# A change to a kernel

A Trainium2 kernel in raw Bass. Each change is traced through the code before it is run; then its result is given, and at the end why.

## The inputs

From the reference program:

~~~python
D_MODEL = 1024
BATCH = 1
SEQ = 512
DEPTH = 2
RET_HEADS = 4
RET_QK_DIM = D_MODEL // RET_HEADS
RET_V_DIM = 2 * RET_QK_DIM
RET_QK_W = RET_HEADS * RET_QK_DIM
RET_V_W = RET_HEADS * RET_V_DIM
RET_CHUNK = 128
ROPE_BASE = 10000.0
SB_HEADS = 16
SB_DIM = 64
SB_W = SB_HEADS * SB_DIM
SB_BLOCK = 128
D_FF = 4 * D_MODEL
N_MOD = 6
EPS = 1e-6
GN_EPS = 1e-5
IN_SPLITS = (RET_QK_W, RET_QK_W, RET_V_W, RET_V_W, SB_W, SB_W, SB_W, D_MODEL, D_MODEL)
IN_W = sum(IN_SPLITS)
kernel_name = "hybrid_retention_stickbreaking_gated_block"
_drawn_inputs = setup_inputs
def setup_inputs(seed: int = 0) -> dict:
    key = jax.random.key(seed)
    ks = jax.random.split(key, 16)
    f32 = jnp.float32
    def w(k, shape, fan_in):
        return jax.random.normal(k, shape, f32) * (fan_in ** -0.5)
    def gain(k, shape):
        return 1.0 + 0.02 * jax.random.normal(k, shape, f32)
    return {
        "x": jax.random.normal(ks[0], (BATCH, SEQ, D_MODEL), f32),
        "c": jax.random.normal(ks[1], (BATCH, D_MODEL), f32),
        "norm_mix_g": gain(ks[2], (DEPTH, D_MODEL)),
        "w_in": w(ks[3], (DEPTH, D_MODEL, IN_W), D_MODEL),
        "w_ret_out": w(ks[4], (DEPTH, RET_V_W, D_MODEL), RET_V_W),
        "w_sb_out": w(ks[5], (DEPTH, SB_W, D_MODEL), SB_W),
        "w_mix_out": w(ks[6], (DEPTH, D_MODEL, D_MODEL), D_MODEL),
        "norm_mlp_g": gain(ks[7], (DEPTH, D_MODEL)),
        "w_up": w(ks[8], (DEPTH, D_MODEL, D_FF), D_MODEL),
        "w_down": w(ks[9], (DEPTH, D_FF, D_MODEL), D_FF),
        "w_ada": w(ks[10], (DEPTH, D_MODEL, N_MOD * D_MODEL), D_MODEL),
        "b_ada": 0.02 * jax.random.normal(ks[11], (DEPTH, N_MOD * D_MODEL), f32),
        "final_g": gain(ks[12], (D_MODEL,)),
    }
def setup_inputs(seed=0):
    import zlib
    import numpy as np
    out = dict(_drawn_inputs(seed))
    spreads = {}
    factors = {'norm_mix_g': 3.283, 'norm_mlp_g': 2.876, 'final_g': 2.878}
    for name, (base, spread) in spreads.items():
        noise = np.random.default_rng([zlib.crc32(name.encode()), seed]).standard_normal(out[name].shape)
        drawn = base * np.exp(spread * noise) if base else spread * noise
        out[name] = __import__('jax').numpy.asarray(drawn.astype(out[name].dtype))
    for name, factor in factors.items():
        out[name] = (out[name] * factor).astype(out[name].dtype)
    return out
~~~

## The kernel

This version passes the check below. Parts that the changes do not touch are left out, as marked.

~~~python
import math
from contextlib import ExitStack
import numpy as np
import concourse.bass as bass
from concourse import mybir
P = 128
D = 1024
OUT_ORDER = [(t + 2 * pair, half) for pair in range(2) for half in range(2) for t in range(2)]
SEQ = 512
DEPTH = 2
KT = D // P
TB = SEQ // P
UNIT = 256
IN_W = 11264
RET_HEADS, RET_QK, RET_V = 4, 256, 512
SB_HEADS, SB_DIM = 16, 64
SB_GROUPS = SB_HEADS * SB_DIM // UNIT
D_FF = 4096
QUARTERS = D_FF // D
# ... lines 20 to 24 left out
RET_LOOPS = RET_HEADS // 2
RET_PAIRS = 8
SB_FIRST = RET_LOOPS * RET_PAIRS * 2
# ... lines 28 to 30 left out
SB_OUT = GB_LAST + 1
MIX = SB_OUT + 4
MLP = MIX + 4
LAYER_UNITS = MLP + 8 * QUARTERS
LAYER_PAIRS = LAYER_UNITS // 2
UNITS = DEPTH * LAYER_UNITS
# ... lines 37 to 39 left out
LANE = P // LANES
ADA_UNITS = MODS * D // UNIT
ADA_BATCH = 4
ADA_LOOP = 3 * ADA_BATCH
assert ADA_LOOP * RET_LOOPS == ADA_UNITS and ADA_FIRST == 2 * ADA_BATCH
ADA_CREDIT = 2
# ... lines 46 to 52 stand in the diff
V_AT, P_AT = 2048, 6144
HALF = SEQ // 2
# ... lines 55 to 60 stand in the diff
    def mark(self, ins):
        ins.then_inc(self.sem, 1)
        self.count += 1
    def settle(self):
        self.eng.wait_ge(self.sem, self.base + self.count)
    def link(self, ins):
        self.mark(ins)
        self.settle()
def hybrid_trunk(nc, x, c, norm_mix_g, w_in, w_ret_out, w_sb_out, w_mix_out, norm_mlp_g,
# ... lines 70 to 72 left out
    ds = bass.ds
    EXP_LN = "natural_log_exp_and_others"
    ctx = ExitStack()
    with ctx:
        def sb(name, shape, dt=f32):
            return ctx.enter_context(nc.sbuf_tensor(name, shape, dt))
        def sem(name):
            return ctx.enter_context(nc.semaphore(name))
        x_T = sb("x_T", [P, KT, SEQ])
        h_hi = sb("h_hi", [P, KT, SEQ], f32r)
        h_lo = sb("h_lo", [P, KT, SEQ], f32r)
# ... lines 84 to 88 left out
        w_raw = sb("w_raw", [P, 2, KT, UNIT])
        w_hi = sb("w_hi", [P, 4, KT, P], f32r)
        w_lo = sb("w_lo", [P, 4, KT, P], f32r)
# ... lines 92 to 95 left out
        v_hi = nc.alloc_sbuf_tensor_at("v_hi", [P, TB, RET_V], f32r, offset=work_base + 4 * V_AT)
# ... lines 97 to 104 left out
        before = sb("before", [P, P + 1])
# ... lines 106 to 114 left out
        def part(at, *shape):
            n = math.prod(shape)
            assert at + n <= WORK
            v = work[:, at:at + n]
            if len(shape) == 2:
                v = v.rearrange("p (a b) -> p a b", a=shape[0])
            if len(shape) == 3:
                v = v.rearrange("p (a b c) -> p a b c", a=shape[0], b=shape[1])
            return v
# ... lines 124 to 130 left out
        x_tok = ya[:, :, :].rearrange("p a b -> p (a b)").rearrange("p (t d) -> p t d", t=TB)
        qk = part(0, 4, SEQ)
        qk_hi = y_hi[:, 4:8, :]
        v_lo = y_lo[:, 4:8, :]
        g_ret = part(4096, TB, SEQ)
        p_ret = part(P_AT, CAUSAL)
# ... lines 137 to 142 stand in the diff
        mean_diff = sb("mean_diff", [P, TB])
        ret_rstd = sb("ret_rstd", [P, TB])
        decay_t = sb("decay_t", [P, SEQ])
        ada_rows = sb("ada_rows", [P, UNIT])
        v_next, v_sb = (part(at, TB, UNIT) for at in (0, 5120))
        terms = part(6144, 2, CAUSAL)
# ... lines 149 to 156 left out
        proj = ctx.enter_context(nc.psum_tensor("proj", [P, 2, SEQ], f32))
        att = ctx.enter_context(nc.psum_tensor("att", [P, 6, SEQ], f32))
# ... lines 159 to 162 left out
        def rstd_of(t):
            return att[:, t, 0:HALF]
        def scaled(g):
            return att[:, 2 + g % 2, 0:HALF]
        def tail_late(j):
            return att[:, TAIL_BANKS[j], 0:HALF]
        def turned_out(t, half):
            return proj[:, half, :] if t == 0 else att[:, (2, 4, 0)[t - 1] + half, :]
# ... lines 171 to 176 stand in the diff
            return OFF[TB - 1 - i]
        def row_wid(i):
            return P * (i + 1)
        def scores_of(a):
            return att_flat[:, 3 * a * SEQ:3 * a * SEQ + CAUSAL]
        rows_in, consts_in = sem("rows_in"), sem("consts_in")
        x_in, out_stored = sem("x_in"), sem("out_stored")
        first_in = [sem(f"first_in{i}") for i in range(FIRST_PAIRS)]
        ada_in = [sem("ada_in0"), sem("ada_in1")]
        ada_summed, ada_added, ada_copied = sem("ada_summed"), sem("ada_added"), sem("ada_copied")
        ada_turned, ada_taken = sem("ada_turned"), sem("ada_taken")
        rows_done, rows_copied = sem("rows_done"), sem("rows_copied")
        first_turned, first_taken = sem("first_turned"), sem("first_taken")
        decay_in, rope_in = sem("decay_in"), sem("rope_in")
        raw_in = [sem("raw_in0"), sem("raw_in1")]
        consts_made, vecs_turned, vecs_ready = sem("consts_made"), sem("vecs_turned"), sem("vecs_ready")
# ... lines 193 to 198 stand in the diff
        x_normed, h_half, h_ready = sem("x_normed"), sem("h_half"), sem("h_ready")
        tail_done, tail_added = sem("tail_done"), sem("tail_added")
        qk_rotated, qk_half, qk_ready = sem("qk_rotated"), sem("qk_half"), sem("qk_ready")
        scores_done, probs_ready, ret_done = sem("scores_done"), sem("probs_ready"), sem("ret_done")
        v_half, probs_made, probs_half = sem("v_half"), sem("probs_made"), sem("probs_half")
        moments_ready, ret_rstd_ready, ret_normed = (
            sem("moments_ready"), sem("ret_rstd_ready"), sem("ret_normed"))
        ret_turned, ret_gated, sig_ready = sem("ret_turned"), sem("ret_gated"), sem("sig_ready")
        z_done, log_ready, logits_ready = sem("z_done"), sem("log_ready"), sem("logits_ready")
        weights_exp, weights_turned, weights_ready = sem("weights_exp"), sem("weights_turned"), sem("weights_ready")
        sb_done, sb_half, sb_ready = sem("sb_done"), sem("sb_half"), sem("sb_ready")
        k_half, q_half, v_now = sem("k_half"), sem("q_half"), sem("v_now")
        gate_used, merged_sum, merged_half, merged_ready = (
            sem("gate_used"), sem("merged_sum"), sem("merged_half"), sem("merged_ready"))
        u_ready, u_half, u_split = sem("u_ready"), sem("u_half"), sem("u_split")
        y_turned, y_stored, y_stored_dve = (
            sem("y_turned"), sem("y_stored"), sem("y_stored_dve"))
        dve_own, act_own = sem("dve_own"), sem("act_own")
# ... lines 217 to 222 left out
        def _(sp):
            bias_rows = b_ada.rearrange("l (n p) -> (l n) p", p=P)
            sp.dma_start(rows[0:bias_rows.shape[0], :], bias_rows).then_inc(rows_in, 16)
            sp.dma_start(x_tok, x.rearrange("b (t p) d -> p (b t) d", p=P)).then_inc(x_in, 16)
            def load_ada(layer, i, k):
                if k < ADA_BATCH:
                    src = wada_v[:, ds(layer, 1), :, ds((ADA_FIRST + k) * UNIT + i * (ADA_LOOP * UNIT), UNIT)]
                else:
                    src = wada_v[:, ds((layer + i) % DEPTH, 1), :, ds((i + 1) % RET_LOOPS * (ADA_LOOP * UNIT) + (k - ADA_BATCH) * UNIT, UNIT)]
                sp.wait_ge(ada_summed, ADA_STEPS * layer + ADA_LOOP * i + k - 1 + ADA_CREDIT)
# ... lines 233 to 239 stand in the diff
                    col = part_of * D + i * UNIT
                    sp.dma_start(first_raw[i][:, :, part_of * UNIT:(part_of + 1) * UNIT],
                                 wada_v[:, 0:1, :, col:col + UNIT].rearrange("p l k n -> p (l k) n")).then_inc(first_in[i], 16)
                if i == 0:
                    load(0, 0, win_v[:, 0:1, :, RQ:RQ + UNIT])
            load(0, 1, win_v[:, 0:1, :, RK:RK + UNIT])
            for layer in range(DEPTH):
# ... lines 247 to 283 left out
            for t in range(TB):
                sp.wait_ge(y_stored_dve if t % 2 == 0 else y_stored, 2 * (t // 2 + 1))
                sp.dma_start(out[0, t * P:(t + 1) * P, :], x_tok[:, t, :]).then_inc(out_stored, 16)
            sp.wait_ge(out_stored, 16 * TB)
        @block.gpsimd
        def _(pool):
# ... lines 290 to 298 left out
                               base=0, pattern=[[1, P]], channel_multiplier=-1).then_inc(consts_made, 1)
            pool.affine_select(out=before[:, :], in_=before[:, :], compare_op=ALU.is_gt, fill=0.0,
                               base=0, pattern=[[-1, P + 1]], channel_multiplier=1).then_inc(consts_made, 1)
            pool.memset(lane_c[:, :], 0.0).then_inc(consts_made, 1)
            pool.wait_ge(consts_made, 9)
# ... lines 304 to 317 stand in the diff
            act.dma_start(decay_t[0:8, 0:P], c.rearrange("b (n p) -> (b n) p", p=P)).then_inc(consts_in, 16)
            act.dma_start(decay_t[8:24, 0:P], norm_mix_g.rearrange("l (n p) -> (l n) p", p=P)).then_inc(consts_in, 16)
            act.dma_start(decay_t[24:40, 0:P], norm_mlp_g.rearrange("l (n p) -> (l n) p", p=P)).then_inc(consts_in, 16)
            act.dma_start(decay_t[40:48, 0:P], final_g.rearrange("(n p) -> n p", p=P)).then_inc(consts_in, 16)
            act.wait_ge(vecs_ready, 1)
# ... lines 323 to 331 left out
            for k in range(KT):
                if k % 2:
                    act.wait_ge(x_turned, k + 1)
                    act.activation(x_T[:, k, :], att[:, k % 6, :], ACT.Copy).then_inc(x_ready, 1)
# ... lines 336 to 338 left out
                square(0, k, at_layer)
            def split_weights(pair, unit, j, part_of=None):
                s = unit % 2
                if part_of != 1:
                    act.wait_ge(raw_in[s], 16 * (pair + unit // 2 + 1))
# ... lines 344 to 350 stand in the diff
                act.wait_ge(bank_free[half], 2 * pair + unit + 2)
            def root(n, t):
                rstd = rstd_of(t)
                act.wait_ge(ms_done, 2 * n + t + 1)
                own.link(act.activation(rstd, rstd, ACT.Ln, bias=eps_c[:, :]))
                act.activation(rstd, rstd, ACT.Exp, scale=-0.5).then_inc(rstd_ready, 1)
            def copy_rows(i):
                act.wait_ge(rows_done, i + 1)
                act.activation(row_sum[:, i % 2, :], att[:, 4 + i % 2, :], ACT.Copy).then_inc(rows_copied, 1)
            def first_root():
                act.wait_ge(ms_done, 2)
                own.link(act.activation(att[:, 0, :], att[:, 0, :], ACT.Ln, bias=eps_c[:, :]))
                act.activation(att[:, 0, :], att[:, 0, :], ACT.Exp, scale=-0.5).then_inc(rstd_ready, 2)
# ... lines 364 to 368 left out
            def high_half(n, g):
# ... lines 370 to 373 left out
                act.activation(h_hi[:, k, HALVES[t]], scaled(g), ACT.Identity,
                               bias=n_shift[:, ds(KT * n + k, 1)]).then_inc(h_half, 1)
# ... lines 376 to 397 left out
            def copy_ada(layer, i, batch):
                act.wait_ge(ada_added, 6 * layer + 3 * i + batch + 1)
                act.activation(ada_rows[:, :], att[:, ADA_BANK, 0:UNIT], ACT.Copy).then_inc(ada_copied, 1)
            def sigmoid(dst, src):
                ins = act.activation(dst, src, ACT.Sigmoid)
                act.preload_act_table_set(EXP_LN)
                return ins
            for layer in range(DEPTH):
                first = layer * LAYER_PAIRS
                if layer == 0:
# ... lines 408 to 415 left out
                    act.dma_start(rope_t, rope).then_inc(rope_in, 16)
                    for j in range(2):
                        split_weights(0, 1, j)
                        first_high(KT - 2 + j)
                for i in range(RET_LOOPS):
                    pair = first + RET_PAIRS * i
# ... lines 422 to 449 stand in the diff
                                           ACT.Copy).then_inc(probs_half, 1)
                        for n in range(4):
                            if n == 2:
                                act.preload_act_table_set(EXP_LN)
                                act.wait_ge(moments_ready, head + 1)
                                own.link(act.activation(ret_rstd[:, :], moments[:, :, 1], ACT.Ln, bias=gn_eps_c[:, :],
# ... lines 456 to 460 left out
                            act.activation(g_ret[:, n, :], proj[:, half, :], ACT.Sigmoid).then_inc(sig_ready, 1)
# ... lines 462 to 469 left out
                def store_k(pair, unit, half):
                    products(pair, unit, half)
                    act.activation(k_hi[:, half, :], proj[:, half, :], ACT.Copy).then_inc(k_half, 1)
# ... lines 473 to 477 left out
                def store_v(pair, unit, half, to=v_next):
                    products(pair, unit, half)
                    act.activation(to[:, 2 * half:2 * half + 2, :],
                                   proj[:, half, :].rearrange("p (a n) -> p a n", a=2),
                                   ACT.Copy).then_inc(bank_free[half], 1)
                def gate(pair, unit, half, dst, done):
                    products(pair, unit, half)
                    sigmoid(dst, proj[:, half, :]).then_inc(done, 1)
# ... lines 486 to 495 left out
                def head_pair_out(n, tile):
                    act.wait_ge(sb_done, n + 1)
                    act.activation(y_hi[:, tile, :], att[:, SB_OUT_BANK:SB_OUT_BANK + 1, :], ACT.Copy).then_inc(sb_half, 1)
# ... lines 499 to 510 left out
                def group(pair, g, at, last):
                    n = 8 * layer + 2 * g
                    logs(n)
                    for half in range(2):
                        act.wait_ge(gate_used, 8 * layer + 2 * g + half + 1)
                        products(pair, at, half)
                        act.activation(gate_t, proj[:, half, :], ACT.Sigmoid).then_inc(bank_free[half], 1)
# ... lines 518 to 536 left out
                    if last:
                        products(pair, at + 2, 0)
                        act.activation(sg[:, 2, :], proj[:, 0, :], ACT.Sigmoid).then_inc(bank_free[0], 1)
                        split_weights(pair, at + 4, 0)
                        products(pair, at + 2, 1)
                        act.activation(sg[:, 3, :], proj[:, 1, :], ACT.Sigmoid).then_inc(bank_free[1], 1)
# ... lines 543 to 563 left out
                for m in range(4):
                    for half in range(2):
                        act.wait_ge(merged_sum, KT * layer + 2 * m + half + 1)
                        act.activation(h_hi[:, 2 * m + half, :], merged_t[:, half, :], ACT.Copy).then_inc(merged_half, 1)
# ... lines 568 to 575 left out
                if layer < DEPTH - 1:
                    act.dma_start(rope_t, rope).then_inc(rope_in, 16)
                def up(pair, f):
                    for m in range(4):
                        for half in range(2):
                            k = 2 * m + half
                            products(pair, MLP + m, half)
                            act.activation(relu_t[:, half, :], proj[:, half, :], ACT.Relu).then_inc(bank_free[half], 1)
                            act.wait_ge(u_ready, KT * (4 * layer + f) + k + 1)
                            act.activation(y_hi[:, k, :], u_t[:, half, :], ACT.Copy).then_inc(u_half, 1)
# ... lines 586 to 606 left out
            for n, (t, half) in enumerate(OUT_ORDER):
                if n % 2 == 1:
                    act.wait_ge(y_turned, n + 1)
                    act.activation(x_tok[:, t, SEQ * half:SEQ * (half + 1)], turned_out(t, half), ACT.Copy).then_inc(y_stored, 1)
        @block.tensor
        def _(pe):
# ... lines 613 to 642 left out
                last.then_inc(first_turned, 1)
            def first_mean_square():
                pe.wait_ge(sq_used, 8)
                pe.matmul(att[:, 0, :], ones[:, :], at_layer[1], start=True, stop=False)
                pe.wait_ge(squared, 10)
                pe.matmul(att[:, 0, :], ones[:, :], at_layer[0][:, 1, :], start=False, stop=True).then_inc(ms_done, 2)
# ... lines 649 to 655 stand in the diff
                            pe.wait_ge(h_ready, 2 * (k + 1))
                        for m, (w, a) in enumerate(((w_hi, h_hi), (w_hi, h_lo), (w_lo, h_hi))):
                            last = pe.matmul(proj[:, j, :], w[:, j, k, :], a[:, k, :],
                                             start=k == 0 and m == 0, stop=k == KT - 1 and m == 2)
                    if ks[-1] == KT - 1:
                        last.then_inc(proj_done, 1)
# ... lines 662 to 685 left out
            def turn_ada(layer, i, batch):
                pe.wait_ge(ada_copied, 6 * layer + 3 * i + batch + 1)
                for j in range(2):
                    last = pe.transpose(att[:, ADA_BANK, UNIT + P * j:UNIT + P * (j + 1)],
                                        ada_rows[:, P * j:P * (j + 1)], ident[:, :])
                last.then_inc(ada_turned, 1)
            def unit_turning_ada(layer, i, pair, unit):
                half_unit(pair, unit, 0, h_hi, h_lo)
                add_ada(layer, i, 2)
                half_unit(pair, unit, 1, h_hi, h_lo)
# ... lines 696 to 702 stand in the diff
                        tile_ready(k)
                    if between and k == KT // 2:
                        between()
                    for n, (w, a) in enumerate(((w_hi, hi), (w_hi, lo), (w_lo, hi))):
                        last = pe.matmul(proj[:, j, :], w[:, slot, k, :], a[:, k, :],
                                         start=k == 0 and n == 0, stop=k == KT - 1 and n == 2)
                last.then_inc(proj_done, 1)
# ... lines 710 to 735 stand in the diff
                    for k in range(KT):
                        for n, (w, a) in enumerate(((w_hi, h_hi), (w_lo, h_hi), (w_hi, h_lo))):
                            last = pe.matmul(
                                proj[:, t // 2, UNIT * (t % 2):UNIT * (t % 2 + 1)].rearrange("p (a n) -> p a n", a=2),
                                a[:, k, t * P:(t + 1) * P], w[:, slot:slot + 2, k, :],
                                start=k == 0 and n == 0, stop=k == KT - 1 and n == 2)
                    if t % 2:
                        last.then_inc(proj_done, 1)
            def mean_square(n, t, buffers):
                pe.wait_ge(sq_used, 8 * n + 7 + t)
                pe.matmul(rstd_of(t), ones[:, :], buffers[1][:, HALVES[t]], start=True, stop=False)
                pe.wait_ge(squared, 10 * n + 8 + 2 * t)
                pe.matmul(rstd_of(t), ones[:, :], buffers[0][:, 1, HALVES[t]], start=False, stop=True).then_inc(ms_done, 1)
            def tail_unit(n, pair, unit, hi, lo, buffers):
                for t in range(2):
# ... lines 751 to 757 stand in the diff
                            if (t, j, k) == (1, 0, KT // 2):
                                mean_square(n, 0, buffers)
                            for m, (w, a) in enumerate(((w_hi, hi), (w_hi, lo), (w_lo, hi))):
                                last = pe.matmul(dst, w[:, slot, k, :], a[:, k, HALVES[t]],
                                                 start=k == 0 and m == 0, stop=k == KT - 1 and m == 2)
                        last.then_inc(tail_done if t == 0 else proj_done, 1)
            def normed_unit(n, pair, unit, buffers):
                for t in range(2):
                    k0 = 0
                    for step in (1, 1, 1, 1, 1, 1, 1, 1) if t == 0 else (1, 1, 1, 1, 4):
# ... lines 768 to 774 stand in the diff
                                    pe.wait_ge(h_ready, NORM_STEPS * n + KT * t + k + 1)
                                for m, (w, a) in enumerate(((w_hi, h_hi), (w_hi, h_lo), (w_lo, h_hi))):
                                    last = pe.matmul(proj[:, j, HALVES[t]], w[:, slot, k, :], a[:, k, HALVES[t]],
                                                     start=k == 0 and m == 0, stop=k == KT - 1 and m == 2)
                            if t == 1 and k0 + step == KT:
                                last.then_inc(proj_done, 1)
# ... lines 781 to 783 left out
            for layer in range(DEPTH):
                first = layer * LAYER_PAIRS
                for i in range(RET_LOOPS):
                    pair = first + RET_PAIRS * i
                    for h in range(2):
                        head = 4 * layer + 2 * i + h
                        u = 6 * h
                        if h == i == 0:
                            if layer > 0:
                                normed_unit(2 * layer, pair, u, at_layer)
                        elif i == 1 and h == 0 and has_ada(layer, 0, 2):
# ... lines 795 to 803 stand in the diff
                                for n, (k, q) in enumerate(((qk_hi, qk_hi), (qk_hi, qk_lo), (qk_lo, qk_hi))):
                                    last = pe.matmul(att_flat[:, OFF[j]:OFF[j] + WID[j]],
                                                     k[:, 2 + half, P * j:P * (j + 1)], q[:, half, P * j:SEQ],
# ... lines 807 to 812 stand in the diff
                        pe.wait_ge(bank_free[1], 2 * pair + u + 5)
                        for t in range(TB):
                            if t == 2:
                                if has_ada(layer, i, h):
                                    turn_ada(layer, i, h)
                                half_unit(pair, u + 4, 1, h_hi, h_lo)
                                if has_ada(layer, i, h):
# ... lines 820 to 827 left out
                        pe.wait_ge(ret_normed, 4 * head + TB)
# ... lines 829 to 839 left out
                def scores(n, g, tile):
                    q_pair, q_unit = (first + 2 * (g - 1), SB_LOOP + 3) if g else (first, SB_FIRST + 2)
                    pe.wait_ge(bank_free[tile], 2 * q_pair + q_unit + 2)
# ... lines 843 to 862 left out
                def outputs(n, tile):
                    pe.wait_ge(weights_ready, 2 * n + 2)
                    for j in range(TB):
                        for a in range(2):
                            col = 2 * SB_DIM * tile + SB_DIM * a
# ... lines 868 to 900 left out
                for m in range(7):
                    hi, lo, unit = (y_hi, y_lo, SB_OUT + m) if m < 4 else (h_hi, h_lo, SB_OUT + m)
                    tile_ready = {0: lambda k: pe.wait_ge(sb_ready, 8 * layer + k + 2),
                                  4: lambda k: pe.wait_ge(merged_ready, KT * layer + k + 1)}.get(m)
# ... lines 905 to 934 left out
        def _(dve):
            own = Chain(dve, dve_own)
# ... lines 937 to 967 left out
            def weigh_rows(acc, raw, done):
                own.link(dve.tensor_scalar(acc, raw[:, 0, :], c_act[:, 0:1], None, ALU.mult))
                for k in range(1, KT):
                    ins = dve.scalar_tensor_tensor(acc, raw[:, k, :], c_act[:, k:k + 1], acc, ALU.mult, ALU.add)
# ... lines 972 to 990 left out
            def first_scale(k):
# ... lines 992 to 995 left out
                dve.scalar_tensor_tensor(att[:, 2 + k % 2, :], x_T[:, k, :], n_scale[:, k:k + 1], att[:, 0, :],
                                         ALU.mult, ALU.mult).then_inc(x_normed, 2)
            def first_low(k):
                dve.wait_ge(h_half, 2 * (k + 1))
                dve.scalar_tensor_tensor(h_lo[:, k, :], att[:, 2 + k % 2, :], n_shift[:, k:k + 1], h_hi[:, k, :],
                                         ALU.add, ALU.subtract).then_inc(h_ready, 2)
            for i in range(FIRST_PAIRS):
                take_first(i)
                ks = (2 * i, 2 * i + 1)
# ... lines 1005 to 1010 left out
            def scale_and_shift(layer, which):
# ... lines 1012 to 1016 left out
                dve.tensor_copy(n_shift[:, ds(KT * n, KT)], mod[:, ds(shift, KT)]).then_inc(mods_ready, 1)
# ... lines 1018 to 1020 left out
            def take_ada(layer, i, batch):
# ... lines 1022 to 1026 left out
                ins = dve.tensor_tensor(cols, cols, turned, ALU.add)
                ins.then_inc(ada_taken, 1)
                dve.wait_ge(ada_taken, 6 * layer + 3 * i + batch + 1)
            def products(pair, unit, half):
                dve.wait_ge(proj_done, 4 * pair + 2 * unit + half + 1)
            def taken(pair, unit, half):
                dve.wait_ge(bank_free[half], 2 * pair + unit + 2)
            def free(ins, half):
                ins.then_inc(bank_free[half], 1)
# ... lines 1036 to 1039 left out
            def add_tail(n, j, t, pair, unit, gate_col):
# ... lines 1041 to 1044 left out
                else:
                    products(pair, unit, j)
                    dve.scalar_tensor_tensor(x, tail_late(j), gate, x, ALU.mult, ALU.add).then_inc(tail_added, 1)
            def scale_step(n, g):
# ... lines 1049 to 1053 left out
                dve.scalar_tensor_tensor(scaled(g), x_T[:, k, HALVES[t]], n_scale[:, ds(KT * n + k, 1)],
                                         rstd_of(t), ALU.mult, ALU.mult).then_inc(x_normed, 1)
            def low_step(n, g):
                k, t = g % KT, g // KT
                dve.wait_ge(h_half, NORM_STEPS * n + g + 1)
                dve.scalar_tensor_tensor(h_lo[:, k, HALVES[t]], scaled(g), n_shift[:, ds(KT * n + k, 1)],
                                         h_hi[:, k, HALVES[t]], ALU.add, ALU.subtract).then_inc(h_ready, 1)
# ... lines 1061 to 1069 left out
            def norm_tail(n, pair, unit, gate_col, buffers, last=False):
# ... lines 1071 to 1079 left out
                else:
                    for g in range(NORM_STEPS):
# ... lines 1082 to 1084 left out
                        dve.scalar_tensor_tensor(y_T[:, k, HALVES[t]], x_T[:, k, HALVES[t]], vecs[:, 5, k:k + 1],
                                                 rstd_of(t), ALU.mult, ALU.mult).then_inc(x_normed, 1)
                        if g in between:
                            between[g]()
            for layer in range(DEPTH):
                first = layer * LAYER_PAIRS
                dve.sem_inc(ada_summed, ADA_CREDIT)
                for i in range(RET_LOOPS):
                    pair = first + RET_PAIRS * i
# ... lines 1094 to 1105 stand in the diff
                            products(pair, u + n, 0)
# ... lines 1107 to 1117 stand in the diff
                        for n in range(2):
                            dve.wait_ge(qk_half, 2 * head + n + 1)
                            dve.tensor_tensor(qk_lo[:, 2 * n:2 * n + 2, :], qk[:, 2 * n:2 * n + 2, :],
                                              qk_hi[:, 2 * n:2 * n + 2, :], ALU.subtract).then_inc(qk_ready, 1)
# ... lines 1122 to 1128 stand in the diff
                            dve.tensor_tensor(p_ret[:, OFF[j]:OFF[j] + WID[j]], att_flat[:, OFF[j]:OFF[j] + WID[j]],
                                              decay_t[:, 0:WID[j]], ALU.mult).then_inc(probs_made, 1)
                        for n, j in enumerate((0, 1, 3, 2)):
                            dve.wait_ge(probs_half, 4 * head + n + 1)
                            ins = dve.tensor_tensor(p_lo[:, OFF[j]:OFF[j] + WID[j]], p_ret[:, OFF[j]:OFF[j] + WID[j]],
                                                    p_hi[:, OFF[j]:OFF[j] + WID[j]], ALU.subtract)
                        ins.then_inc(probs_ready, 1)
                        def silu(n):
                            dve.wait_ge(sig_ready, 4 * head + n + 1)
                            free(dve.tensor_tensor(g_ret[:, n, :], g_ret[:, n, :], proj[:, n % 2, :], ALU.mult), n % 2)
                        def moments_of(t):
                            dve.wait_ge(ret_done, 4 * head + t + 1)
# ... lines 1141 to 1156 left out
                        dve.tensor_tensor(moments[:, :, 1], moments[:, :, 1], mean_diff[:, :],
                                          ALU.add).then_inc(moments_ready, 1)
                        dve.wait_ge(ret_rstd_ready, head + 1)
                        for t in range(TB):
                            dve.tensor_scalar(qk[:, t, :], att[:, RET_BANKS[t], :], moments[:, t, 0:1],
                                              ret_rstd[:, t:t + 1], ALU.subtract, ALU.mult).then_inc(ret_normed, 1)
                        silu(2)
                        taken(pair, u + 5, 0)
                        for e in range(4):
# ... lines 1166 to 1168 left out
                            dve.wait_ge(ret_turned, 4 * head + e + 1)
                            own.link(dve.tensor_tensor(gated_t, g_ret[:, e, :], att[:, TURNED_BANKS[e], :], ALU.mult))
                            own.link(dve.tensor_copy(y_hi[:, 4 * h + e, :], gated_t))
                            dve.tensor_tensor(y_lo[:, 4 * h + e, :], gated_t, y_hi[:, 4 * h + e, :],
                                              ALU.subtract).then_inc(ret_gated, 1)
                            dve.wait_ge(ret_gated, 4 * head + e + 1)
# ... lines 1175 to 1190 left out
                def log_weights(n, a):
# ... lines 1192 to 1196 left out
                    dve.tensor_tensor(logits[:, a, :], scores_of(a), logits[:, a, :],
                                      ALU.subtract).then_inc(logits_ready, 1)
# ... lines 1199 to 1201 left out
                def low_output(n, tile):
                    dve.wait_ge(sb_half, n + 1)
                    dve.tensor_tensor(y_lo[:, tile, :], att[:, SB_OUT_BANK:SB_OUT_BANK + 1, :], y_hi[:, tile, :],
                                      ALU.subtract).then_inc(sb_ready, 1)
# ... lines 1206 to 1300 left out
    half = RET_QK // 2
# ... lines 1302 to 1324 left out
~~~

## The check

Each version is built for the chip and then run in the instruction-level simulator with its race detector on. The run must end, and the outputs must be finite and agree with the reference within bounds. A version can fail by a data race, a semaphore race, a deadlock, NaN or inf, wrong values, a read of memory that it has not written, or a refusal by the build. The simulator fills memory that was never written with NaN and refuses most reads of bytes that still belong to an earlier tile.

## Change 1, to the kernel above

~~~diff
--- before.py
+++ after.py
@@ -46,7 +46,7 @@
 def has_ada(layer, i, batch):
     return layer < DEPTH - 1 or i < RET_LOOPS - 1 or batch == 0
 ADA_STEPS = ADA_UNITS + ADA_CREDIT
-LO_CREDIT = 4
+LO_CREDIT = 8
 OFF = [0, 512, 1024, 896]
 WID = [SEQ - P * j for j in range(TB)]
 CAUSAL = sum(WID)
@@ -55,6 +55,24 @@
 HALVES = (slice(0, HALF), slice(HALF, SEQ))
 NORM_STEPS = 2 * KT
 BIG = 3.0e38
+RET_UNITS = 6
+BEHIND_V = (RET_UNITS, 2 * RET_UNITS)
+BEHIND_HALVES = ({4: 3, 5: 1, RET_UNITS + 4: 3, RET_UNITS + 5: 1}, {4: 2, RET_UNITS + 4: 2})
+KH = KT // 2
+WHOLE = slice(0, KT)
+K_HALVES = (slice(0, KH), slice(KH, KT))
+def low_order(layer):
+    order, pair = [], layer * LAYER_PAIRS
+    for unit in range(LAYER_UNITS):
+        head_unit = unit % (2 * RET_PAIRS) if unit < SB_FIRST else 2 * RET_UNITS
+        at = head_unit % RET_UNITS if head_unit < 2 * RET_UNITS else 0
+        if at == 3:
+            order += [(unit, j, ks) for ks in K_HALVES for j in range(2)]
+        elif at == 4:
+            order += [(unit + n, j, ks) for ks in K_HALVES for n in range(2) for j in range(2)]
+        elif at != 5:
+            order += [(unit, j, WHOLE) for j in range(2)]
+    return order
 class Chain:
     def __init__(self, eng, sem):
         self.eng, self.sem, self.base, self.count = eng, sem, 0, 0
@@ -137,6 +155,7 @@
         p_hi = y_hi[:, 4:8, :].rearrange("p a b -> p (a b)")[:, 0:CAUSAL]
         rope_t = part(8192, 2, SEQ)
         rot = part(7680, SEQ)
+        rot_too = part(P_AT, SEQ)
         gated_t = rot
         stats = sb("stats", [P, TB, 6])
         moments = sb("moments", [P, TB, 2])
@@ -171,6 +190,8 @@
         RET_BANKS = [3, 4, 5, 2]
         TURNED_BANKS = [0, 1, 3, 4]
         SB_OUT_BANK = 5
+        def v_of(t):
+            return att[:, 4 + t, :] if t < 2 else proj[:, t - 2, :]
         ADA_BANK = RET_BANKS[2]
         ADA_COLS = slice(UNIT, 2 * UNIT)
         def row_at(i):
@@ -193,6 +214,7 @@
         x_turned, x_ready, x_ready_dve = sem("x_turned"), sem("x_ready"), sem("x_ready_dve")
         c_sig, c_ready, c_spread, mods_ready = sem("c_sig"), sem("c_ready"), sem("c_spread"), sem("mods_ready")
         hi_ready, lo_ready = sem("hi_ready"), sem("lo_ready")
+        k_used, v_used, v_taken = sem("k_used"), sem("v_used"), sem("v_taken")
         proj_done = sem("proj_done")
         bank_free = [sem("bank_free0"), sem("bank_free1")]
         squared, sq_used, ms_done, rstd_ready = sem("squared"), sem("sq_used"), sem("ms_done"), sem("rstd_ready")
@@ -233,7 +255,8 @@
                 sp.dma_start(ada_raw[:, k % 2:k % 2 + 1, :, :], src).then_inc(ada_in[k % 2], 16)
             def load(pair, unit, src):
                 s = unit % 2
-                sp.wait_ge(lo_ready, 4 * pair + 2 * unit - 2 + LO_CREDIT)
+                late = 2 if unit in BEHIND_V else 0
+                sp.wait_ge(lo_ready, 8 * pair + 4 * unit - 4 + late + LO_CREDIT)
                 sp.dma_start(w_raw[:, s:s + 1, :, :], src).then_inc(raw_in[s], 16)
             for i in range(FIRST_PAIRS):
                 for part_of in range(2):
@@ -304,14 +327,16 @@
             for g in range(LANES):
                 pool.memset(lane_c[LANE * g:LANE * g + 1, :], 1.0).then_inc(consts_made, 1)
             pool.sem_inc(lo_ready, LO_CREDIT)
-            with pool.Fori(0, UNITS // 2) as v:
-                for s in range(4):
-                    pool.wait_ge(hi_ready, 4 * v + s + 1)
-                    for part_of in range(4):
-                        ks = slice(2 * part_of, 2 * part_of + 2)
-                        ins = pool.tensor_tensor(w_lo[:, s, ks, :], w_raw[:, s // 2, ks, P * (s % 2):P * (s % 2 + 1)],
-                                                 w_hi[:, s, ks, :], ALU.subtract)
-                    ins.then_inc(lo_ready, 1)
+            counted = 0
+            for layer in range(DEPTH):
+                for unit, j, ks in low_order(layer):
+                    s, slot = unit % 2, 2 * (unit % 2) + j
+                    counted += (ks.stop - ks.start) // KH
+                    pool.wait_ge(hi_ready, counted)
+                    for k in range(ks.start, ks.stop, 2):
+                        ins = pool.tensor_tensor(w_lo[:, slot, k:k + 2, :], w_raw[:, s, k:k + 2, P * j:P * (j + 1)],
+                                                 w_hi[:, slot, k:k + 2, :], ALU.subtract)
+                    ins.then_inc(lo_ready, (ks.stop - ks.start) // KH)
         @block.scalar
         def _(act):
             own = Chain(act, act_own)
@@ -344,7 +369,13 @@
                 ks = slice(0, KT) if part_of is None else slice(KT // 2 * part_of, KT // 2 * (part_of + 1))
                 ins = act.activation(w_hi[:, 2 * s + j, ks, :], w_raw[:, s, ks, P * j:P * (j + 1)], ACT.Copy)
                 if part_of != 0:
-                    ins.then_inc(hi_ready, 1)
+                    ins.then_inc(hi_ready, 2)
+            def split_half(pair, unit, j, kh):
+                s = unit % 2
+                act.wait_ge(raw_in[s], 16 * (pair + unit // 2 + 1))
+                ks = K_HALVES[kh]
+                act.activation(w_hi[:, 2 * s + j, ks, :], w_raw[:, s, ks, P * j:P * (j + 1)],
+                               ACT.Copy).then_inc(hi_ready, 1)
             def products(pair, unit, j):
                 act.wait_ge(proj_done, 4 * pair + 2 * unit + j + 1)
             def added(pair, unit, half):
@@ -422,28 +453,36 @@
                     for j in range(2):
                         head = 4 * layer + 2 * i + j
                         u = 6 * j
-                        for unit in (u, u + 1):
+                        for half in range(2):
+                            products(pair, u, half)
+                            if half == 0:
+                                if i == 1 and j == 0 and has_ada(layer, 0, 2):
+                                    copy_ada(layer, 0, 2)
+                                act.dma_start(decay_t[:, :], decay[:, ds(2 * i + j, 1), :].rearrange("p a n -> p (a n)")
+                                              ).then_inc(decay_in, 16)
+                            split_weights(pair, u + 2, half)
+                        for kh in range(2):
+                            if kh == 0:
+                                act.wait_ge(k_used, head + 1)
+                            else:
+                                products(pair, u + 1, 1)
                             for half in range(2):
-                                products(pair, unit, half)
-                                if unit == u and half == 0:
-                                    if i == 1 and j == 0 and has_ada(layer, 0, 2):
-                                        copy_ada(layer, 0, 2)
-                                    act.dma_start(decay_t[:, :], decay[:, ds(2 * i + j, 1), :].rearrange("p a n -> p (a n)")
-                                                  ).then_inc(decay_in, 16)
-                                split_weights(pair, unit + 2, half)
+                                split_half(pair, u + 3, half, kh)
                         for n in range(2):
                             act.wait_ge(qk_rotated, 2 * head + n + 1)
                             act.activation(qk_hi[:, 2 * n:2 * n + 2, :], qk[:, 2 * n:2 * n + 2, :],
                                            ACT.Copy).then_inc(qk_half, 1)
-                        for unit in (u + 2, u + 3):
+                        act.wait_ge(v_used, head + 1)
+                        for unit in (u + 4, u + 5):
                             for half in range(2):
-                                products(pair, unit, half)
-                                col = UNIT * (unit - u - 2)
-                                act.activation(v_hi[:, 2 * half:2 * half + 2, col:col + UNIT],
-                                               proj[:, half, :].rearrange("p (a n) -> p a n", a=2),
-                                               ACT.Copy).then_inc(v_half, 1)
-                            for half in range(2):
-                                split_weights(pair, unit + 2, half)
+                                split_half(pair, unit, half, 0)
+                        products(pair, u + 3, 1)
+                        for half in range(2):
+                            split_half(pair, u + 4, half, 1)
+                        for t in (2, 3, 0, 1):
+                            act.activation(v_hi[:, t, :], v_of(t), ACT.Copy).then_inc(v_half, 1)
+                        for half in range(2):
+                            split_half(pair, u + 5, half, 1)
                         for n, j in enumerate((0, 1, 3, 2)):
                             act.wait_ge(probs_made, 4 * head + n + 1)
                             act.activation(p_hi[:, OFF[j]:OFF[j] + WID[j]], p_ret[:, OFF[j]:OFF[j] + WID[j]],
@@ -649,7 +688,7 @@
             def first_products(ks):
                 for j in range(2):
                     if ks[0] == 0:
-                        pe.wait_ge(lo_ready, j + 1 + LO_CREDIT)
+                        pe.wait_ge(lo_ready, 2 * (j + 1) + LO_CREDIT)
                         pe.wait_ge(bank_free[j], 1)
                     for k in ks:
                         if j == 0:
@@ -696,7 +735,8 @@
                 turn_ada(layer, i, 2)
             def half_unit(pair, unit, j, hi, lo, tile_ready=None, between=None):
                 slot = 2 * (unit % 2) + j
-                pe.wait_ge(lo_ready, 4 * pair + 2 * unit + j + 1 + LO_CREDIT)
+                behind = BEHIND_HALVES[j].get(unit, 0)
+                pe.wait_ge(lo_ready, 8 * pair + 4 * unit + 2 * (j + 1) + behind + LO_CREDIT)
                 pe.wait_ge(bank_free[j], 2 * pair + unit + 1)
                 for k in range(KT):
                     if tile_ready:
@@ -710,26 +750,43 @@
             def whole_unit(pair, unit, hi, lo, tile_ready=None):
                 for j in range(2):
                     half_unit(pair, unit, j, hi, lo, tile_ready if j == 0 else None)
-            def first_unit(pair, unit, hi, lo, tile_ready, steps):
+            def first_unit(pair, unit, hi, lo, tile_ready, steps, used=None):
                 k0 = 0
                 for step in steps:
                     for j in range(2):
                         slot = 2 * (unit % 2) + j
                         if k0 == 0:
-                            pe.wait_ge(lo_ready, 4 * pair + 2 * unit + j + 1 + LO_CREDIT)
+                            pe.wait_ge(lo_ready, 8 * pair + 4 * unit + 2 * (j + 1) + LO_CREDIT)
                             pe.wait_ge(bank_free[j], 2 * pair + unit + 1)
                         for k in range(k0, k0 + step):
-                            if j == 0:
+                            if j == 0 and tile_ready:
                                 tile_ready(k)
                             for n, (w, a) in enumerate(((w_hi, hi), (w_hi, lo), (w_lo, hi))):
                                 last = pe.matmul(proj[:, j, :], w[:, slot, k, :], a[:, k, :],
                                                  start=k == 0 and n == 0, stop=k == KT - 1 and n == 2)
                         if k0 + step == KT:
                             last.then_inc(proj_done, 1)
+                        elif used is not None and j == 1:
+                            last.then_inc(used, 1)
                     k0 += step
+            def v_units(pair, unit):
+                for kh in range(2):
+                    pe.wait_ge(lo_ready, 8 * pair + 4 * (unit + 1) + 2 * (kh + 1) + LO_CREDIT)
+                    for k in range(KH * kh, KH * (kh + 1)):
+                        for t in range(TB):
+                            if k == 0 and t in (0, 3):
+                                pe.wait_ge(bank_free[t // 2], 2 * pair + unit + 1)
+                            for n, (w, a) in enumerate(((w_hi, h_hi), (w_lo, h_hi), (w_hi, h_lo))):
+                                last = pe.matmul(v_of(t).rearrange("p (a n) -> p a n", a=4),
+                                                 a[:, k, t * P:(t + 1) * P], w[:, :, k, :],
+                                                 start=k == 0 and n == 0, stop=k == KT - 1 and n == 2)
+                            if k == KT - 1:
+                                last.then_inc(proj_done, 1)
+                    if kh == 0:
+                        last.then_inc(v_used, 1)
             def token_unit(pair, unit):
                 slot = 2 * (unit % 2)
-                pe.wait_ge(lo_ready, 4 * pair + 2 * unit + 2 + LO_CREDIT)
+                pe.wait_ge(lo_ready, 8 * pair + 4 * unit + 4 + LO_CREDIT)
                 for t in range(TB):
                     if t % 2 == 0:
                         pe.wait_ge(bank_free[t // 2], 2 * pair + unit + 1)
@@ -751,7 +808,7 @@
                     for j in range(2):
                         slot = 2 * (unit % 2) + j
                         if t == 0:
-                            pe.wait_ge(lo_ready, 4 * pair + 2 * unit + j + 1 + LO_CREDIT)
+                            pe.wait_ge(lo_ready, 8 * pair + 4 * unit + 2 * (j + 1) + LO_CREDIT)
                             pe.wait_ge(bank_free[j], 2 * pair + unit + 1)
                         dst = proj[:, j, HALVES[0]] if t == 0 else tail_late(j)
                         for k in range(KT):
@@ -768,7 +825,7 @@
                         for j in range(2):
                             slot = 2 * (unit % 2) + j
                             if t == k0 == 0:
-                                pe.wait_ge(lo_ready, 4 * pair + 2 * unit + j + 1 + LO_CREDIT)
+                                pe.wait_ge(lo_ready, 8 * pair + 4 * unit + 2 * (j + 1) + LO_CREDIT)
                                 pe.wait_ge(bank_free[j], 2 * pair + unit + 1)
                             for k in range(k0, k0 + step):
                                 if j == 0:
@@ -795,9 +852,8 @@
                             unit_turning_ada(layer, 0, pair, u)
                         else:
                             whole_unit(pair, u, h_hi, h_lo)
-                        whole_unit(pair, u + 1, h_hi, h_lo)
-                        token_unit(pair, u + 2)
-                        token_unit(pair, u + 3)
+                        first_unit(pair, u + 1, h_hi, h_lo, None, (KH, KH), k_used)
+                        v_units(pair, u + 2)
                         pe.wait_ge(qk_ready, 2 * head + 2)
                         for j in range(TB):
                             for half in range(2):
@@ -807,6 +863,7 @@
                                                      start=half == 0 and n == 0, stop=half == 1 and n == 2)
                         last.then_inc(scores_done, 1)
                         half_unit(pair, u + 4, 0, h_hi, h_lo)
+                        pe.wait_ge(v_taken, 2 * head + 2)
                         if has_ada(layer, i, h):
                             add_ada(layer, i, h)
                         pe.wait_ge(probs_ready, head + 1)
@@ -1094,12 +1151,10 @@
                     for h in range(2):
                         head = 4 * layer + 2 * i + h
                         u = 6 * h
-                        def low_v(n):
-                            half, col = n % 2, UNIT * (n // 2)
+                        def low_v(n, t):
                             dve.wait_ge(v_half, 4 * head + n + 1)
-                            free(dve.tensor_tensor(v_lo[:, 2 * half:2 * half + 2, col:col + UNIT],
-                                                   proj[:, half, :].rearrange("p (a n) -> p a n", a=2),
-                                                   v_hi[:, 2 * half:2 * half + 2, col:col + UNIT], ALU.subtract), half)
+                            dve.tensor_tensor(v_lo[:, t, :], v_of(t), v_hi[:, t, :], ALU.subtract
+                                              ).then_inc(*((v_taken, 1) if t < 2 else (bank_free[t - 2], 2)))
                         dve.wait_ge(rope_in, 16 * layer + 16)
                         for n in range(2):
                             a, b = qk[:, 2 * n, :], qk[:, 2 * n + 1, :]
@@ -1107,11 +1162,12 @@
                             dve.tensor_tensor(a, proj[:, 0, :], rope_t[:, 0, :], ALU.mult)
                             free(dve.tensor_tensor(b, proj[:, 0, :], rope_t[:, 1, :], ALU.mult), 0)
                             products(pair, u + n, 1)
-                            own.link(dve.tensor_tensor(rot, proj[:, 1, :], rope_t[:, 1, :], ALU.mult))
+                            own.mark(dve.tensor_tensor(rot, proj[:, 1, :], rope_t[:, 1, :], ALU.mult))
+                            free(dve.tensor_tensor(rot_too, proj[:, 1, :], rope_t[:, 0, :], ALU.mult), 1)
+                            own.settle()
                             own.link(dve.tensor_tensor(a, a, rot, ALU.subtract))
-                            free(dve.tensor_tensor(rot, proj[:, 1, :], rope_t[:, 0, :], ALU.mult), 1)
-                            dve.wait_ge(bank_free[1], 2 * pair + u + n + 2)
-                            dve.tensor_tensor(b, b, rot, ALU.add).then_inc(qk_rotated, 1)
+                            taken(pair, u + n, 1)
+                            dve.tensor_tensor(b, b, rot_too, ALU.add).then_inc(qk_rotated, 1)
                             dve.wait_ge(qk_rotated, 2 * head + n + 1)
                             if n == 0 and i == 1 and h == 0 and has_ada(layer, 0, 2):
                                 take_ada(layer, 0, 2)
@@ -1122,7 +1178,8 @@
                         for q in range(4):
                             if has_ada(layer, i, h):
                                 sum_ada(layer, i, ADA_BATCH * h + q)
-                            low_v(q)
+                        for n, t in enumerate((2, 3, 0, 1)):
+                            low_v(n, t)
                         dve.wait_ge(decay_in, 16 * head + 16)
                         dve.wait_ge(scores_done, head + 1)
                         for j in (0, 1, 3, 2):
~~~

### Trace

1. Hunks in order.
 - `LO_CREDIT` 4 to 8; new constants, `low_order`.
 - `rot_too` at work 6144..6656; `v_of` on att 4, att 5, proj 0, proj 1.
 - Semaphores `k_used`, `v_used`, `v_taken`.
 - SP `load` wait rescaled, with `late`.
 - Pool `Fori` replaced by an unrolled walk of `low_order`.
 - ACT: `hi_ready` +2, `split_half`, head schedule, `v_hi` copies.
 - PE: waits rescaled, `first_unit` gains `used`, `v_units` replaces two token units, one `v_taken` wait.
 - DVE: `low_v` per token tile, rope through `rot_too`.

2. Pool order against ACT order. For a head at u=0, `low_order` gives units 0, 1, 2 whole; then (3,0,k0),(3,1,k0),(3,0,k1),(3,1,k1); then (4,0),(4,1),(5,0),(5,1) at k0 and the same four at k1; `at == 5` adds nothing. ACT issues u+2 by half, u+3 with `kh` outer, u+4 and u+5 at 0, then u+4 at 1, then u+5 at 1. The sequences are equal. Whole units count 2 per j on both sides. In a unit split in parts only the later part increments, by 2. Units 12 to 15 and those from 32 up map to `at` 0 and stay whole. For u=6, 9 and 10 give `at` 3 and 4.

3. `lo_ready` values relative to 8*pair+8, u=0. Unit 2 ends at 12; unit 3 passes 13, 14, 15, 16; then 17 to 20 for the k0 pieces, 21 and 22 for unit 4's k1, 23 and 24 for unit 5's k1. `v_units` with unit=2 waits 12+2=14 and 16: correct. `half_unit(4,0)` waits 16+2+3=21, (4,1) waits 20+2=22, (5,0) waits 20+2+1=23, (5,1) waits 24. For u=6 the same offsets follow keys 10 and 11.

4. Could SP overwrite `w_raw` too soon? Unit 4 waits 12 and unit 5 waits 16, the ends of units 2 and 3. Unit 6 would wait 20, but unit 4 ends at 22; `late` makes it 22. Unit 7 waits 24. Unit 12 waits 46, the end of unit 10. Unit 0 waits 4 and unit 1 waits 8, met by the credit alone. The calls of `load` in the loop are left out; the printed form relies on units 6 and 12 being named relative to the loop's pair, as the other engines name them.

5. Could `split_half` overwrite weights PE still reads? u+3 k0 waits `k_used` at head+1. `first_unit` with steps (4,4) increments it at k0=0, j=1, after both columns' k 0..3; `products(pair, u + 1, 1)` guards k 4..7. u+4 and u+5 k0 wait `v_used`, set on the last matmul of `kh == 0`; k1 waits `products(pair, u + 3, 1)`, 4*pair+2u+8, reached by the fourth `proj_done` increment in `v_units`. The Trainium skill's TensorE page says matmuls complete in program order, so each mark covers earlier ones. `w_lo` follows through `hi_ready`.

6. `v_units` shapes. `w[:, :, k, :]` is [P,4,128], 512 columns, filling one 2 KiB bank. Slots 0,1 hold u+2 and slots 2,3 hold u+3 (u is even), so the columns are the old 0..255 and 256..511. Four groups are open at once, each in its own bank with one `start`; the Trainium skill's PSUM page limits a clear to the written bank, so none clears another. The last increments fall at k=7 only, so `v_used` shares no instruction with them.

7. Are the four banks free when `v_units` starts? t=0 waits `bank_free[0]` at 2*pair+u+3, unit u+1's release, before proj 0 is written at t=2; t=3 waits `bank_free[1]` before proj 1. Att 4 and 5 have no wait of their own. Their last DVE readers are `ret_normed` (banks 3,4,5,2) and the turned tiles (0,1,3,4), with a `ret_gated` wait per tile, all preceding this head's rope work. The ADA case: at i=1, h=0 batch 2 uses bank 5, and `take_ada(layer, 0, 2)` sits after n=0 with its `ada_taken` wait, before n=1 releases bank 0. That release is what t=0 awaits. Closed. Layer starts use banks 4 and 5 for transposes, row sums and perhaps the tail; their consumers are ordered before `v_units` through the norm chain.

8. Bank reuse afterwards. DVE's t=2 and t=3 add 2 to each `bank_free`, from 2*pair+u+3 to u+5, which `half_unit(u+4)` and the printed output wait require. No remaining printed wait needs the skipped u+4. Scores use flat columns 0..1279, banks 0 to 2, away from 4 and 5. `add_ada` writes bank 5, and `pe.wait_ge(v_taken, 2 * head + 2)` stands before it: two increments per head. The outputs in banks 3, 4, 5, 2 follow that wait too.

9. `v_hi`/`v_lo`. ACT copies t in (2,3,0,1) after all four `proj_done`. DVE takes the same order with `v_half` at 4*head+n+1, so the two engines never share a bank. Is the output multiply safe now that t=0,1 come last? `bank_free[1]` alone would no longer cover them; `v_taken` does. Old `v_hi` readers are earlier on PE than `products(u+3,1)`. DVE has one PSUM operand, legal.

10. Rope. `rot` is marked, `rot_too` frees bank 1, then `own.settle()` waits for `rot` before `a - rot`. `taken(pair, u+n, 1)` waits 2*pair+u+n+2, `rot_too`'s own increment, before `b + rot_too`. Is b itself complete? Its write increments `bank_free[0]` only, but it precedes `rot` and `rot_too` in DVE's strict queue. The Trainium skill's VectorE page warns of a stale read between two consecutive operations and says a semaphore or an intervening operation removes it; here waits on two later operations lie between.

11. Does `rot_too` (6144..6656) hit live data? It overlaps `p_ret` (6144..7424). ACT's reads of the previous head's `p_ret` end with `probs_half`, all four awaited by DVE; DVE's reads of `p_ret` precede its waits on its own `ret_gated`. `terms` at 6144 belongs to the stick-breaking phase, finished before the next layer. Within a head `qk_rotated` separates n=0 from n=1 and both from `p_ret`. `g_ret` ends at 6144, `rot` starts at 7680.

12. Could the moved waits lock? DVE now runs all four `sum_ada` before any `low_v`. Those need ADA loads; SP may first sit at unit u+4 or u+5, needing 12 and 16. ACT reaches both without DVE's sums of this head: the u+2 and u+3 splits follow units u and u+1, whose bank waits come from work earlier on DVE. Loading u+8 needs u+6, which needs both halves of u+4; half 1 follows `probs_ready`, behind the four sums before this change as well. The interleaving of SP's loads is left out, but this dependency is not new. ACT's `qk_hi` copies come after the u+3 splits and need only unit u+1. No cycle.

13. The riskiest accesses are v tiles 0 and 1 in att 4 and 5, closed on entry by the t=0 `bank_free` wait behind `take_ada`, and on exit by the `v_taken` wait before `add_ada`. Counts, slots, columns and order agree in every printed line. The residual risk is in unseen SP loads and unseen tenants of the work area. The forecast is a pass.

Verdict before the run: it passes the check (chance of passing: 86 in 100).

### Result

The version passed the check. It also gave the right result on a Trainium2 chip.

## Why change 1 passed

A near version deadlocked:

~~~text
DeadlockException: Deadlock detected!
simulate(): machine quiescent with 64 timeline(s) still parked — deadlock:
  core 0 I-17223: parked on SemWait { wait: SyncWait { sync_type: semaphore, id: 151, ant_name: Some("qk_half"), wait_mode: sem_ge_imm, wait_value: Some(1), wait_reg: None }, receive_overhead_ns: 7 }
  core 0 I-2532: parked on SemWait { wait: SyncWait { sync_type: semaphore, id: 135, ant_name: Some("k_used"), wait_mode: sem_ge_imm, wait_value: Some(2), wait_reg: None }, receive_overhead_ns: 4 }
[cut]
~~~

From that version to this one:

~~~diff
--- before.py
+++ after.py
@@ -58,4 +58,5 @@
 RET_UNITS = 6
 BEHIND_V = (RET_UNITS, 2 * RET_UNITS)
+BEHIND_HALVES = ({4: 3, 5: 1, RET_UNITS + 4: 3, RET_UNITS + 5: 1}, {4: 2, RET_UNITS + 4: 2})
 KH = KT // 2
 WHOLE = slice(0, KT)
@@ -462,5 +463,8 @@
                             split_weights(pair, u + 2, half)
                         for kh in range(2):
-                            act.wait_ge(k_used, 2 * head + kh + 1)
+                            if kh == 0:
+                                act.wait_ge(k_used, head + 1)
+                            else:
+                                products(pair, u + 1, 1)
                             for half in range(2):
                                 split_half(pair, u + 3, half, kh)
@@ -469,13 +473,12 @@
                             act.activation(qk_hi[:, 2 * n:2 * n + 2, :], qk[:, 2 * n:2 * n + 2, :],
                                            ACT.Copy).then_inc(qk_half, 1)
-                        act.wait_ge(v_used, 2 * head + 1)
+                        act.wait_ge(v_used, head + 1)
                         for unit in (u + 4, u + 5):
                             for half in range(2):
                                 split_half(pair, unit, half, 0)
-                        act.wait_ge(v_used, 2 * head + 2)
+                        products(pair, u + 3, 1)
                         for half in range(2):
                             split_half(pair, u + 4, half, 1)
                         for t in (2, 3, 0, 1):
-                            products(pair, u + 2 + t // 2, t % 2)
                             act.activation(v_hi[:, t, :], v_of(t), ACT.Copy).then_inc(v_half, 1)
                         for half in range(2):
@@ -733,6 +736,6 @@
             def half_unit(pair, unit, j, hi, lo, tile_ready=None, between=None):
                 slot = 2 * (unit % 2) + j
-                late = 2 if j == 0 and unit in (4, 4 + RET_UNITS) else 0
-                pe.wait_ge(lo_ready, 8 * pair + 4 * unit + 2 * (j + 1) + 2 * late + LO_CREDIT)
+                behind = BEHIND_HALVES[j].get(unit, 0)
+                pe.wait_ge(lo_ready, 8 * pair + 4 * unit + 2 * (j + 1) + behind + LO_CREDIT)
                 pe.wait_ge(bank_free[j], 2 * pair + unit + 1)
                 for k in range(KT):
~~~

The split of unit u+3 overwrites `w_hi` columns that `first_unit` for u+1 still reads, so each wait must match an increment that exists. With steps (KH, KH), `elif used is not None and j == 1` raises `k_used` once per head; the last step raises `proj_done` instead. The passing line waits `k_used` for head+1, then uses `products(pair, u + 1, 1)` for the second half.

The near version waited `2 * head + kh + 1`. At head 0, kh 1, that is 2, while PE gives 1. The message shows that wait parked on `k_used` at 2 (I-2532). The `qk_hi` copies stand behind it on ACT, so `qk_half` never reaches 1; I-17223 is likely the DVE wait before `qk_lo`. The rule comes from the code: one increment per head.

Its `v_used` wait for 2*head+2 has the same fault, since `v_units` increments only at `kh == 0` (not run). Its `lo_ready` wait for the first half of unit 5 was 22 relative to 8*pair+8, where that half's second K piece completes at 23 (not run). `BEHIND_HALVES` makes it 23.

The trace in hindsight. The forecast was right. Step 5 decided it: one `k_used` at k0=0, j=1, one `v_used` after `kh == 0`, and `proj_done` for the later halves. Step 3's recount also holds: 14 and 16 for `v_units`, then 21, 22, 23, 24 for units 4 and 5. Steps 4 and 12 rest partly on the left-out SP loop, step 7 on left-out layer starts, and step 11 on the end of the stick-breaking phase. The pass settles these doubts for the simulator; the chip run gave the right result, which does not by itself prove every ordering.

To carry over. When a unit's completion is split into halves with new semaphores, count the increments each producer makes per head and match every consumer's threshold to them, especially where the last half signals another semaphore. For a count shared by interleaved pieces, recompute each half's completion value.
